# A change to a kernel

A Trainium2 kernel in Tile for eight cores. Each change is traced through the code before it is run; then its result is given, and at the end why.

## The inputs

From the reference program:

~~~python
D_MODEL = 1024
BATCH = 1
SEQ = 512
DEPTH = 1
SSD_EXPAND = 2
D_INNER = SSD_EXPAND * D_MODEL
SSD_HEAD_DIM = 64
SSD_HEADS = D_INNER // SSD_HEAD_DIM
SSD_GROUPS = 8
SSD_STATE = 128
SSD_CONV = 5
SSD_CHUNK = 128
CONV_DIM = D_INNER + 2 * SSD_GROUPS * SSD_STATE
ATTN_HEAD_DIM = 64
ATTN_Q_HEADS = D_MODEL // ATTN_HEAD_DIM
ATTN_KV_HEADS = 4
ATTN_WIDTH = ATTN_Q_HEADS * ATTN_HEAD_DIM
KV_WIDTH = ATTN_KV_HEADS * ATTN_HEAD_DIM
WINDOW = 128
BLOCK = 128
N_BUCKETS = 32
MAX_DISTANCE = 128
D_FF = 4 * D_MODEL
EPS = 1e-6
IN_SPLITS = (D_INNER, CONV_DIM, 2 * SSD_HEADS, ATTN_WIDTH, KV_WIDTH, KV_WIDTH, 2 * D_MODEL)
N_IN = sum(IN_SPLITS)
kernel_name = 'hybrid_ssd_swa_encoder'
_drawn_inputs = setup_float32
def setup_float32(seed: int = 0) -> dict:
    key = jax.random.key(0)
    ks = jax.random.split(key, 24)
    f32 = jnp.float32
    nrm = lambda k, shape, s: jax.random.normal(k, shape, f32) * s
    gain = lambda k, shape: 1.0 + 0.05 * jax.random.normal(k, shape, f32)
    dt0 = jnp.exp(jax.random.uniform(ks[10], (DEPTH, 2, SSD_HEADS), f32, math.log(1e-3), math.log(1e-1)))
    return {
        'x': jax.random.normal(ks[0], (BATCH, SEQ, D_MODEL), f32),
        'pre_mix_norm': gain(ks[1], (DEPTH, D_MODEL)),
        'w_in': nrm(ks[2], (DEPTH, D_MODEL, N_IN), D_MODEL ** -0.5),
        'b_gate': nrm(ks[3], (DEPTH, 2 * D_MODEL), 0.1),
        'conv_w': nrm(ks[4], (DEPTH, SSD_CONV, 1, CONV_DIM), SSD_CONV ** -0.5),
        'conv_b': nrm(ks[5], (DEPTH, CONV_DIM), 0.02),
        'dt_bias': dt0 + jnp.log(-jnp.expm1(-dt0)),
        'a_log': jnp.log(jax.random.uniform(ks[6], (DEPTH, 2, SSD_HEADS), f32, 1.0, 16.0)),
        'd_skip': gain(ks[7], (DEPTH, SSD_HEADS)),
        'ssd_norm': gain(ks[8], (DEPTH, D_INNER)),
        'w_ssd_out': nrm(ks[9], (DEPTH, D_INNER, D_MODEL), D_INNER ** -0.5),
        'attn_sink': nrm(ks[11], (DEPTH, ATTN_Q_HEADS), 0.5),
        'rel_bias_table': nrm(ks[12], (N_BUCKETS, ATTN_Q_HEADS), 0.5),
        'w_attn_out': nrm(ks[13], (DEPTH, ATTN_WIDTH, D_MODEL), ATTN_WIDTH ** -0.5),
        'w_o': nrm(ks[14], (DEPTH, D_MODEL, D_MODEL), D_MODEL ** -0.5),
        'post_mix_norm': gain(ks[15], (DEPTH, D_MODEL)),
        'pre_mlp_norm': gain(ks[16], (DEPTH, D_MODEL)),
        'w_mlp_in': nrm(ks[17], (DEPTH, D_MODEL, D_FF), D_MODEL ** -0.5),
        'w_mlp_out': nrm(ks[18], (DEPTH, D_FF, D_MODEL), D_FF ** -0.5),
        'post_mlp_norm': gain(ks[19], (DEPTH, D_MODEL)),
    }
def setup_float32(seed=0):
    import zlib
    import numpy as np
    out = dict(_drawn_inputs(seed))
    spreads = {}
    factors = {'d_skip': 3.011, 'attn_sink': 8.0, 'conv_b': 2.76}
    for name, (base, spread) in spreads.items():
        noise = np.random.default_rng([zlib.crc32(name.encode()), seed]).standard_normal(out[name].shape)
        drawn = base * np.exp(spread * noise) if base else spread * noise
        out[name] = __import__('jax').numpy.asarray(drawn.astype(out[name].dtype))
    for name, factor in factors.items():
        out[name] = (out[name] * factor).astype(out[name].dtype)
    return out
def setup_inputs():
    return {k: jnp.asarray(v).astype(jnp.bfloat16) for k, v in setup_float32(0).items()}
~~~

## The kernel

This version passes the check below.

~~~python
from concourse import mybir
import concourse.bass as bass
import numpy as np
import ml_dtypes
BF = mybir.dt.bfloat16
F32 = mybir.dt.float32
OP = mybir.AluOpType
AF = mybir.ActivationFunctionType
AX = mybir.AxisListType
ALL = ("core_a", "core_b", "hbm")
NEG = -1e30
EPS = 1e-6
W_X, W_B, W_C, W_DT, W_Q, W_K, W_V, W_G = 2048, 4096, 5120, 6144, 6208, 7232, 7488, 7744
BUCKET_START = [0, 1, 2, 3, 4, 5, 6, 7, 8, 12, 16, 23, 32, 46, 64, 91]
def input_shard_spec():
    return {
        "ssd_norm": (None, ALL),
        "d_skip": (None, ALL),
        "rel_bias_table": (None, ALL),
        "attn_sink": (None, ALL),
        "dt_bias": (None, None, ALL),
        "a_log": (None, None, ALL),
    }
def _constants():
    i = np.arange(128)
    ident = np.eye(128)
    upper = (i[:, None] <= i[None, :]).astype(np.float64)
    lower = (i[:, None] >= i[None, :]).astype(np.float64)
    mask_f = np.where(i[None, :] >= i[:, None], 0.0, NEG)
    mask_b = np.where(i[None, :] <= i[:, None], 0.0, NEG)
    ones = np.ones((128, 128))
    sel = np.zeros((128, 8, 128))
    for dh in range(8):
        sel[dh, dh, :] = 1.0
        sel[8 + dh, dh, :] = 1.0
    ind = np.zeros((8, 4, 128))
    for hl in range(2):
        for c in range(4):
            ind[hl * 4 + c, c, :] = 1.0
    hot = np.zeros((128, 512))
    for m in range(511):
        rel = m - 255
        n = abs(rel)
        if n > 128:
            hot[32, m] = NEG
        else:
            b = max(k for k in range(16) if BUCKET_START[k] <= n)
            hot[b + (16 if rel > 0 else 0), m] = 1.0
    bf = lambda a: np.ascontiguousarray(a).astype(ml_dtypes.bfloat16)
    return (bf(np.concatenate([ident, upper, lower, mask_f, mask_b], 1)), bf(sel[0:16].reshape(16, -1)),
            bf(ind.reshape(8, -1)), bf(hot[0:33]))
def kernel(tc, ins, outs):
    nc = tc.nc
    V, S, G, T = nc.vector, nc.scalar, nc.gpsimd, nc.tensor
    GROUP = [list(range(8))]
    pid = nc.partition_id()
    cdram, sdram, idram, hdram = (nc.inline_tensor(c, name="const%d" % i) for i, c in enumerate(_constants()))
    x = ins["x"][0]
    w_in = ins["w_in"][0].rearrange("(k p) c -> p k c", p=128)
    with tc.sbuf_pool(name="sb", bufs=1) as sb, \
            tc.sbuf_pool(name="wk", bufs=2) as wk, \
            tc.psum_pool(name="pm", bufs=3) as pm, \
            tc.psum_pool(name="pt", bufs=2) as pt, \
            tc.psum_pool(name="pa", bufs=3) as pa, \
            tc.tile_pool(name="dr", bufs=1, space=bass.MemoryType.DRAM) as dr:
        def mm(shape=(128, 512), dt=F32):
            return pm.tile(list(shape), dt, name="mm")
        def tp(shape):
            t_ = pt.tile([128, 1024], BF, name="tp")
            n = int(np.prod(shape[1:]))
            v = t_[0:shape[0], 0:n]
            return v if len(shape) == 2 else v.rearrange("p (a b) -> p a b", a=shape[1])
        def at():
            return pa.tile([128, 512], F32, name="at")
        eps = sb.tile([128, 1], F32, name="eps")
        V.memset(eps[:], EPS)
        sched = tc.manual_schedule(engines={mybir.EngineType.Activation, mybir.EngineType.PE})
        sched.__enter__()
        warm = sb.tile([128, 512], BF, name="warm", tag="sq")
        V.memset(warm[:], 0.0)
        wps = at()
        for i in range(8):
            T.matmul(wps[:], warm[:, 0:128], warm[:], start=True, stop=True)
        xh = sb.tile([128, 2, 4, 1024], BF, name="xh", tag="a16")
        xt = xh[:, 0]
        for t in range(4):
            nc.sync.dma_start(out=xt[:, t, :], in_=x[t * 128:(t + 1) * 128, :])
        cst = sb.tile([128, 640], BF, name="cst")
        S.dma_start(out=cst[:, 0:128], in_=cdram[:, 0:128])
        S.preload_act_table_set("natural_log_exp_and_others")
        ident, upper, lower, mask_f, mask_b = (cst[:, 128 * n:128 * n + 128] for n in range(5))
        def rows(ap, k):
            return ap.rearrange("(k p) -> k p", k=k)
        g1r = sb.tile([8, 128], BF, name="g1r")
        S.dma_start(out=g1r[:], in_=rows(ins["pre_mix_norm"][0], 8))
        tab = sb.tile([64, 2], BF, name="tab")
        G.memset(tab[32:33, :], 1.0)
        S.dma_start(out=tab[0:32, :], in_=ins["rel_bias_table"][:, :])
        hot = sb.tile([33, 512], BF, name="hot")
        S.dma_start(out=hot[:], in_=hdram[:, :])
        small = sb.tile([128, 16], BF, name="small")
        m8 = sb.tile([128, 4, 8, 128], BF, name="m8", tag="m8")
        sel0, selb, wq = m8[:, 0], m8[:, 1], m8[:, 2]
        wkk = m8[:, 3].rearrange("p k (a f) -> p k a f", a=2)
        csr = sb.tile([128, 512], BF, name="csr", tag="csr")
        for t_ in (csr, sel0, selb):
            V.memset(t_[:] if t_ is csr else t_, 0.0)
        prow = sb.tile([32, 128], BF, name="prow")
        G.memset(prow[:], 0.0)
        cw = ins["conv_w"][0, :, 0, :]
        cb = ins["conv_b"][0]
        ch_off = [pid * 256, pid * 256 + 128, pid * 128 + 2048, pid * 128 + 3072]
        for t in range(4):
            G.dma_start(out=prow[5 * t:5 * t + 5, :], in_=cw[:, bass.ds(ch_off[t], 128)])
        G.dma_start(out=prow[20:22, :], in_=rows(cb[bass.ds(pid * 256, 256)], 2))
        G.dma_start(out=prow[22:24, :], in_=cb[2048:4096].rearrange("(h c) -> h c", h=2)[:, bass.ds(pid * 128, 128)])
        G.dma_start(out=prow[24:26, :], in_=rows(ins["ssd_norm"][0], 2))
        G.dma_start(out=prow[26:28, :], in_=rows(ins["b_gate"][0][bass.ds(pid * 256, 256)], 2))
        dsk = sb.tile([128, 4], BF, name="dsk")
        G.dma_start(out=dsk[:], in_=ins["d_skip"][0:1, :].broadcast_to([128, 4]))
        snk = sb.tile([128, 2], BF, name="snk")
        G.dma_start(out=snk[:], in_=ins["attn_sink"][0:1, :].broadcast_to([128, 2]))
        xo = sb.tile([64, 1024], BF, name="xo", tag="sq")
        G.dma_start(out=xo[:], in_=x[bass.ds(pid * 64, 64), :])
        prow2 = sb.tile([24, 128], BF, name="prow2")
        for n, nm in enumerate(("post_mix_norm", "pre_mlp_norm", "post_mlp_norm")):
            G.dma_start(out=prow2[8 * n:8 * n + 8, :], in_=rows(ins[nm][0], 8))
        wxz = sb.tile([128, 8, 512], BF, name="wxz", tag="wxz")
        wgb = sb.tile([128, 8, 512], BF, name="wgb", tag="wgb")
        wvd = sb.tile([128, 8, 72], BF, name="wvd")
        kvh = pid // 2
        def wload(out, col, n):
            nc.sync.dma_start(out=out, in_=w_in[:, :, bass.ds(col, n)])
        for d in range(2):
            wload(wvd[:, :, 64 + 4 * d:68 + 4 * d], pid * 4 + (W_DT + 32 * d), 4)
        wload(wvd[:, :, 0:64], kvh * 64 + W_V, 64)
        nc.sync.dma_start(out=small[:, 0:8].rearrange("p (d r) -> p d r", d=2), in_=ins["dt_bias"][0].unsqueeze(0).broadcast_to([128, 2, 4]))
        nc.sync.dma_start(out=small[:, 8:16].rearrange("p (d r) -> p d r", d=2), in_=ins["a_log"][0].unsqueeze(0).broadcast_to([128, 2, 4]))
        wload(wgb[:, :, 0:128], pid * 128 + W_B, 128)
        nc.sync.dma_start(out=cst[:, 128:], in_=cdram[:, 128:])
        wload(wgb[:, :, 128:256], pid * 128 + W_C, 128)
        for t_ in (sel0, selb):
            nc.sync.dma_start(out=t_[0:16].rearrange("p a b -> p (a b)"), in_=sdram[:, :])
        nc.sync.dma_start(out=csr[32:40, :], in_=idram[:, :])
        wload(wxz[:, :, 0:256], pid * 256 + W_X, 256)
        wload(wq, pid * 128 + W_Q, 128)
        wload(wkk[:, :, 0, :], kvh * 64 + W_K, 64)
        tabb = sb.tile([64, 2, 128], BF, name="tabb")
        V.tensor_copy(tabb[0:33], tab[0:33, :].unsqueeze(2).broadcast_to([33, 2, 128]))
        scr = dr.tile([2, 128, 512], BF, name="scr")
        vec = sb.tile([128, 2, 512], BF, name="vec", tag="v2")
        bias = sb.tile([128, 2, 386], BF, name="bias")
        def bulk(out, name, k0, c0=0, c1=1024):
            k = out.shape[1]
            return nc.sync.dma_start(out=out, in_=ins[name][0].rearrange("(k p) c -> p k c", p=128)[:, k0:k0 + k, c0:c1])
        def behind(inst, *after):
            for a_ in after:
                tc.add_manual_dep(inst.ins, a_.ins.name, mybir.DependencyInfo(mybir.DependencyClass.Sync, mybir.DependencyReason.DATA), reason="load after exchange")
        w1_home = ["w1a", "w1e", "cv", "m8", "wxz", "hT", "wgb", "Es"]
        w2_home = ["ecs", "hx", "wa0", "wa1", "ws0", "ws1", "ws2", "ws3"]
        w1, w2 = [], []
        def load_w1(i):
            w = sb.tile([128, 8, 512], BF, name="w1_%d" % i, tag=w1_home[i])
            i_ = bulk(w[:], "w_mlp_in", 0, 512 * i, 512 * i + 512)
            w1.append(w)
            return i_
        def load_w2(i):
            w = sb.tile([128, 4, 1024], BF, name="w2_%d" % i, tag=w2_home[i])
            i_ = bulk(w[:], "w_mlp_out", 4 * i)
            w2.append(w)
            return i_
        ones = sb.tile([128, 3, 128], BF, name="ones")
        for n, val in enumerate((1.0, 1.0 / 256, 1.0 / 1024)):
            G.memset(ones[:, n], val)
        ones1, ones256, ones1024 = (ones[:, n] for n in range(3))
        ss = sb.tile([128, 4], F32, name="ss")
        rs = sb.tile([128, 4], F32, name="rs")
        lnv = sb.tile([128, 4], F32, name="lnv")
        hT = sb.tile([128, 8, 512], BF, name="hT", tag="hT")
        g1f = sb.tile([128, 8], F32, name="g1f")
        junk = sb.tile([128, 2, 1024], BF, name="junk", tag="z4")
        with tc.high_priority(), tc.manual_schedule(engines={mybir.EngineType.DVE}):
            bank = lambda: pa.tile([128, 4, 256], BF, name="at")
            hp = [[mm((128, 4, 256), BF), mm((128, 4, 256), BF)], [mm((128, 4, 256), BF), bank()]]
            def evac(k, h, on_act):
                src, dst, g = hp[h][k // 4][:, k % 4, :], hT[:, k, 256 * h:256 * h + 256], g1f[:, k:k + 1]
                if on_act:
                    S.activation(dst, src, AF.Copy, scale=g)
                else:
                    V.tensor_scalar(out=dst, in0=src, scalar1=g, scalar2=None, op0=OP.mult)
            def square(t):
                if t % 2 == 0:
                    S.activation(junk[:, 0], xt[:, t, :], AF.Square, accum_out=ss[:, t:t + 1])
                else:
                    V.scalar_tensor_tensor(out=junk[:, 1], in0=xt[:, t, :], scalar=1.0, in1=xt[:, t, :],
                                           op0=OP.mult, op1=OP.mult, accum_out=ss[:, t:t + 1])
            def scale(t):
                S.activation(lnv[:, t:t + 1], ss[:, t:t + 1], AF.Ln, bias=eps[:], scale=1.0 / 1024)
                S.activation(rs[:, t:t + 1], lnv[:, t:t + 1], AF.Exp, scale=-0.5)
                V.tensor_scalar(out=xh[:, 1, t], in0=xt[:, t, :], scalar1=rs[:, t:t + 1], scalar2=None, op0=OP.mult)
            def turn(t, dummies=0):
                for k in range(8):
                    T.transpose(hp[t // 2][k // 4][:, k % 4, (t % 2) * 128:(t % 2) * 128 + 128], xh[:, 1, t, k * 128:(k + 1) * 128], ident)
                for _ in range(dummies):
                    T.matmul(wps[:], warm[:, 0:128], warm[:], start=True, stop=True)
            gps = tp([128, 8])
            T.transpose(gps, g1r[:], ident[0:8, 0:8])
            square(0)
            square(1)
            V.tensor_copy(g1f[:], gps)
            scale(0)
            scale(1)
            square(2)
            square(3)
            turn(0)
            turn(1)
            scale(2)
            turn(2, 2)
            scale(3)
            turn(3, 2)
            for k in range(8):
                evac(k, 0, k in (0, 2, 4, 6, 7))
            for k in range(8):
                evac(k, 1, k in (2, 6))
        class Proj:
            def __init__(self, lhs, done):
                self.lhs, self.done, self.k = lhs, done, 0
            def run(self, n=8):
                if self.k == 0:
                    self.ps = mm()
                for _ in range(n):
                    k = self.k
                    T.matmul(self.ps[:], self.lhs(k), hT[:, k, :], start=k == 0, stop=k == 7)
                    self.k += 1
                if self.k == 8:
                    self.done(self.ps)
        vps = mm((128, 4, 128))
        for t in range(4):
            for k in range(8):
                T.matmul(vps[:, t, 0:72], hT[:, k, t * 128:(t + 1) * 128], wvd[:, k, :], start=k == 0, stop=k == 7)
        vt = sb.tile([128, 4, 64], BF, name="vt")
        S.copy(vt[:], vps[:, :, 0:64])
        cvb = sb.tile([128, 4, 516 + 640], BF, name="cvb", tag="cv")
        dg = cvb[:, :, 516:].rearrange("p t (k c) -> p t k c", k=5)
        ucv = cvb[:, :, 0:516]
        G.memset(ucv[:, :, 0:2], 0.0)
        G.memset(ucv[:, :, 514:516], 0.0)
        conv_lhs = [lambda k: wxz[:, k, 0:128], lambda k: wxz[:, k, 128:256], lambda k: wgb[:, k, 0:128], lambda k: wgb[:, k, 128:256]]
        def to_ucv(t, eng):
            def f(ps):
                eng(ucv[:, t, 2:514], ps[:])
            return f
        px = [Proj(conv_lhs[t], to_ucv(t, V.tensor_copy)) for t in range(4)]
        qk = sb.tile([128, 2, 512], BF, name="qk", tag="x2")
        qT, kT = qk[:, 0], qk[:, 1]
        pq = Proj(lambda k: wq[:, k, :], lambda ps: V.tensor_scalar(out=qT, in0=ps[:], scalar1=0.125, scalar2=None, op0=OP.mult))
        V.tensor_copy(wkk[:, :, 1, :], wkk[:, :, 0, :])
        pk = Proj(lambda k: wkk[:, k, :, :].rearrange("p a b -> p (a b)"), lambda ps: V.tensor_copy(kT, ps[:]))
        zr = sb.tile([128, 4, 512], BF, name="zr", tag="z4")[:, 0:2]
        pz = [Proj(lambda k, t=t: wxz[:, k, 256 + t * 128:384 + t * 128], lambda ps, t=t: S.copy(zr[:, t], ps[:])) for t in range(2)]
        gps_ = {}
        pg_ = [Proj(lambda k, t=t: wgb[:, k, 256 + t * 128:384 + t * 128], lambda ps, t=t: gps_.__setitem__(t, ps)) for t in range(2)]
        def sm(name, dt=F32, shape=(128, 4, 8)):
            return sb.tile(list(shape), dt, name=name)
        hp_ = tc.high_priority()
        hp_.__enter__()
        dtr, dta, dte, dtl, dtv = sm("dtr"), sm("dta"), sm("dte"), sm("dtl"), sm("dtv")
        V.tensor_tensor(out=dtr[:], in0=vps[:, :, 64:72], in1=small[:, 0:8].unsqueeze(1).broadcast_to([128, 4, 8]), op=OP.add)
        V.scalar_tensor_tensor(out=dta[:], in0=dtr[:], scalar=-1.0, in1=dtr[:], op0=OP.mult, op1=OP.min)
        S.activation(dte[:], dta[:], AF.Exp)
        S.activation(dtl[:], dte[:], AF.Ln, bias=1.0)
        V.scalar_tensor_tensor(out=dtv[:], in0=dtr[:], scalar=0.0, in1=dtl[:], op0=OP.max, op1=OP.add)
        ea = sm("ea", F32, (128, 8))
        S.activation(ea[:], small[:, 8:16], AF.Exp)
        av, ah, al = sm("av"), sm("ah", BF), sm("al", BF)
        V.scalar_tensor_tensor(out=av[:], in0=dtv[:], scalar=-1.0, in1=ea[:].unsqueeze(1).broadcast_to([128, 4, 8]), op0=OP.mult, op1=OP.mult)
        V.tensor_copy(ah[:], av[:])
        V.tensor_tensor(out=al[:], in0=av[:], in1=ah[:], op=OP.subtract)
        dtm, lndt = sm("dtm"), sm("lndt")
        V.tensor_scalar(out=dtm[:], in0=dtv[:], scalar1=1e-18, scalar2=None, op0=OP.max)
        S.activation(lndt[:], dtm[:], AF.Ln)
        hp_.__exit__(None, None, None)
        px[2].run(4)
        pps = tp([128, 32])
        T.transpose(pps, prow[:], ident[0:32, 0:32])
        pf = sb.tile([128, 32], F32, name="pf")
        V.tensor_copy(pf[:], pps)
        CW, CB_, NW, BG, G2, G3, G4 = 0, 20, 24, 26, 0, 8, 16
        for t in range(4):
            for k in range(5):
                if t < 2:
                    G.tensor_scalar(out=dg[:, t, k, :], in0=ident, scalar1=pf[:, 5 * t + k:5 * t + k + 1], scalar2=None, op0=OP.mult)
                else:
                    S.activation(dg[:, t, k, :], ident, AF.Copy, scale=pf[:, 5 * t + k:5 * t + k + 1])
        dgd = sb.tile([128, 2, 128], BF, name="dgd")
        bgh = sb.tile([128, 2], F32, name="bgh")
        V.tensor_scalar(out=bgh[:], in0=pf[:, BG:BG + 2], scalar1=0.5, scalar2=None, op0=OP.mult)
        dskf = sb.tile([128, 2], F32, name="dskf")
        for j in range(2):
            V.tensor_copy(dskf[64 * j:64 * j + 64, :], dsk[64 * j:64 * j + 64, :].rearrange("p (h j) -> p h j", j=2)[:, :, j])
        for q in range(2):
            S.activation(dgd[:, q, :], ident, AF.Copy, scale=dskf[:, q:q + 1])
        px[2].run(4)
        px[3].run(4)
        for a in range(2):
            bps = at()
            T.matmul(bps[:], tabb[0:33, a, :], hot[:], start=True, stop=True)
            S.copy(vec[:, a, :], bps[:])
            nc.sync.dma_start(out=scr[a], in_=vec[:, a, :])
        wload(wxz[:, :, 256:512], pid * 256, 256)
        for a in range(2):
            flat = scr[a].flatten()
            nc.sync.dma_start(out=bias[:, a, 1:385],
                        in_=flat[127:127 + 128 * 511].rearrange("(p f) -> p f", f=511)[:, 0:384])
            V.tensor_copy(bias[:, a, 0:1], snk[:, a:a + 1])
            V.tensor_copy(bias[:, a, 385:386], snk[:, a:a + 1])
        wload(wgb[:, :, 256:512], pid * 256 + W_G, 256)
        wao = [sb.tile([128, 4, 1024], BF, name="wao%d" % i, tag="wa%d" % i) for i in range(2)]
        wso = [sb.tile([128, 4, 1024], BF, name="wso%d" % i, tag="ws%d" % i) for i in range(4)]
        for i in range(2):
            bulk(wao[i][:], "w_attn_out", 4 * i)
        for i in range(4):
            bulk(wso[i][:], "w_ssd_out", 4 * i)
        wo = sb.tile([128, 8, 1024], BF, name="wo", tag="a16")
        bulk(wo[:], "w_o", 0)
        load_w1(0)
        load_w1(1)
        csp = mm((128, 2, 4, 8))
        for d, tri in ((0, upper), (1, lower)):
            for n, src in enumerate((ah, al)):
                T.matmul(csp[:, 0, :, 4 * d:4 * d + 4], tri, src[:, :, 4 * d:4 * d + 4], start=n == 0, stop=n == 1)
        for n, src in enumerate((ah, al)):
            T.matmul(csp[:, 1], ones1, src[:], start=n == 0, stop=n == 1)
        hp_ = tc.high_priority()
        hp_.__enter__()
        cs = sm("cs", F32, (128, 2, 4, 8))
        V.tensor_copy(cs[:], csp[:])
        cshl = sm("cshl", BF, (128, 4, 16))
        V.tensor_copy(cshl[:, :, 0:8], cs[:, 0])
        V.tensor_tensor(out=cshl[:, :, 8:16], in0=cs[:, 0], in1=cshl[:, :, 0:8], op=OP.subtract)
        sbias, bhl = sm("sbias"), sm("bhl", BF, (128, 8, 2, 4))
        V.tensor_tensor(out=sbias[:], in0=lndt[:], in1=cs[:, 0], op=OP.subtract)
        sbv = sbias[:].rearrange("p c d -> p d c")
        V.tensor_copy(bhl[:, :, 0], sbv)
        V.tensor_tensor(out=bhl[:, :, 1], in0=sbv, in1=bhl[:, :, 0], op=OP.subtract)
        wsum, wexp, dec = sm("wsum"), sm("wexp", BF), sm("dec")
        V.tensor_tensor(out=wsum[:], in0=sbias[:], in1=cs[:, 1], op=OP.add)
        S.activation(wexp[:], wsum[:], AF.Exp)
        S.activation(dec[:], cs[:, 1], AF.Exp)
        hp_.__exit__(None, None, None)
        px[3].run(4)
        px[0].run(8)
        hp_ = tc.high_priority()
        hp_.__enter__()
        crp = tp([16, 4, 128])
        for c in range(4):
            T.transpose(crp[:, c, :], cshl[:, c, :], ident)
        V.tensor_copy(csr[0:16, :], crp.rearrange("p a b -> p (a b)"))
        brp = tp([40, 8, 128])
        for dh in range(8):
            T.transpose(brp[32:40, dh, :], bhl[:, dh].rearrange("p a b -> p (a b)"), ident)
        V.tensor_copy(selb[32:40], brp[32:40])
        hp_.__exit__(None, None, None)
        Es = sb.tile([128, 8, 512], BF, name="Es", tag="Es")
        ecs = sb.tile([128, 8, 512], BF, name="ecs", tag="ecs")[:, :, 0:384]
        def decay(dh):
            d = dh // 4
            lo = 128 if d == 0 else 0
            ep, dp = at(), at()
            T.matmul(ep[:, 0:384], sel0[:, dh, :], csr[:, lo:lo + 384], start=True, stop=True)
            T.matmul(dp[:], selb[:, dh, :], csr[:], start=True, stop=False)
            T.matmul(dp[:].rearrange("p (c l) -> p c l", c=4), ident,
                     (mask_f if d == 0 else mask_b).unsqueeze(1).broadcast_to([128, 4, 128]), start=False, stop=True)
            S.activation(ecs[:, dh, :], ep[:, 0:384], AF.Exp)
            S.activation(Es[:, dh, :], dp[:], AF.Exp)
            if d == 1:
                G.tensor_tensor(out=Es[:, dh - 4, :], in0=Es[:, dh - 4, :], in1=Es[:, dh, :], op=OP.add)
        def conv(t):
            cps = mm()
            for k in range(5):
                T.matmul(cps[:], dg[:, t, k, :], ucv[:, t, k:k + 512], start=k == 0, stop=k == 4)
            return lambda: S.activation(xc[:, t, :], cps[:], AF.Silu, bias=pf[:, CB_ + t:CB_ + t + 1])
        xc = sb.tile([128, 4, 512], BF, name="xc")
        decay(0)
        px[1].run(4)
        decay(4)
        px[1].run(4)
        decay(1)
        pq.run(4)
        decay(5)
        pq.run(4)
        decay(2)
        pk.run(4)
        decay(6)
        pk.run(4)
        decay(3)
        silu_b = conv(2)
        decay(7)
        silu_c = conv(3)
        silu_b()
        silu_c()
        conv(0)()
        conv(1)()
        S.preload_act_table_set("natural_log_exp_and_others")
        sendA = sb.tile([128, 8, 3, 64], BF, name="sendA")
        xtok = sb.tile([128, 4, 3, 128], BF, name="xtok")
        hx = sb.tile([128, 2, 2, 4, 256], BF, name="hx", tag="hx")
        xw = hx[:, 0].rearrange("p d c (r f) -> p c d r f", f=64)
        hst = hx[:, 1]
        cbs = sb.tile([128, 512], BF, name="cbs", tag="cbs")
        def token_major(c):
            xp = tp([128, 3, 128])
            for t in range(3):
                T.transpose(xp[:, t, :], xc[:, t, c * 128:(c + 1) * 128], ident)
            V.tensor_copy(xtok[:, c], xp)
            for d in range(2):
                if (d == 0 and c == 3) or (d == 1 and c == 0):
                    continue
                G.tensor_tensor(out=xw[:, c, d], in0=xtok[:, c, 0:2, :].rearrange("p a (b f) -> p (a b) f", b=2),
                                in1=wexp[:, c, 4 * d:4 * d + 4].unsqueeze(2).broadcast_to([128, 4, 64]), op=OP.mult)
        def state(d, n):
            c = ([0, 1, 2] if d == 0 else [3, 2, 1])[n]
            nxt = 1 if d == 0 else -1
            sp = mm((128, 256))
            T.matmul(sp[:], xtok[:, c, 2, :], xw[:, c, d].rearrange("p a b -> p (a b)"), start=True, stop=True)
            if n == 0:
                V.tensor_copy(hst[:, d, c + nxt, :], sp[:])
            else:
                tmp = wk.tile([128, 256], F32, name="stmp")
                V.tensor_tensor(out=tmp[:].rearrange("p (a b) -> p a b", a=4),
                                in0=hst[:, d, c, :].rearrange("p (a b) -> p a b", a=4),
                                in1=dec[:, c, 4 * d:4 * d + 4].unsqueeze(2).broadcast_to([128, 4, 64]), op=OP.mult)
                V.tensor_tensor(out=hst[:, d, c + nxt, :], in0=sp[:], in1=tmp[:], op=OP.add)
        def scores(b):
            k0, k1 = max(b - 1, 0), min(b + 1, 3)
            nk = k1 - k0 + 1
            lo = 129 if b == 0 else 0
            wd = nk * 128 + 1
            q0 = 0 if b == 0 else 1
            sp = [at(), at()]
            for a in range(2):
                T.matmul(sp[a][:, 0:wd], ident, bias[:, a, lo:lo + wd], start=True, stop=False)
            for a in range(2):
                T.matmul(sp[a][:, q0:q0 + nk * 128], qT[64 * a:64 * a + 64, b * 128:(b + 1) * 128],
                         kT[64 * a:64 * a + 64, k0 * 128:(k1 + 1) * 128], start=False, stop=True)
            nm = wk.tile([128, 2], F32, name="nm")
            for a in range(2):
                V.tensor_reduce(out=nm[:, a:a + 1], in_=sp[a][:, 0:wd], axis=AX.X, op=OP.max, negate=True)
            p = wk.tile([128, 2, 385], BF, name="p")
            den = wk.tile([128, 2], F32, name="den")
            for a in range(2):
                S.activation(p[:, a, 0:wd], sp[a][:, 0:wd], AF.Exp, bias=nm[:, a:a + 1], accum_out=den[:, a:a + 1])
            return b, p, den, k0, nk, q0
        def turned(b, p, den, k0, nk, q0):
            pT = wk.tile([128, 2, 3, 128], BF, name="pT")
            for a in range(2):
                pp = tp([128, 3, 128])
                for k in range(nk):
                    T.transpose(pp[:, k, :], p[:, a, q0 + k * 128:q0 + (k + 1) * 128], ident)
                V.tensor_copy(pT[:, a, 0:nk, :], pp[:, 0:nk, :])
            return b, pT, den, k0, nk
        def values(b, pT, den, k0, nk):
            rv = wk.tile([128, 2], F32, name="rv")
            V.reciprocal(rv[:], den[:])
            po = mm((128, 2, 64))
            for a in range(2):
                for k in range(nk):
                    T.matmul(po[:, a, :], pT[:, a, k, :], vt[:, k0 + k, :], start=k == 0, stop=k == nk - 1)
            on = wk.tile([128, 2, 64], BF, name="on")
            V.tensor_tensor(out=on[:], in0=po[:], in1=rv[:].unsqueeze(2).broadcast_to([128, 2, 64]), op=OP.mult)
            return b, on
        def back(b, on):
            oT = tp([128, 128])
            T.transpose(oT, on[:].rearrange("p a f -> p (a f)"), ident)
            V.tensor_copy(sendA[:, 2 * b:2 * b + 2, 0, :], oT.rearrange("p (s f) -> p s f", s=2))
        sc0 = scores(0)
        cbp = mm((128, 4, 128))
        for c in range(4):
            T.matmul(cbp[:, c, :], xc[:, 2, c * 128:(c + 1) * 128], xc[:, 3, c * 128:(c + 1) * 128], start=True, stop=True)
        V.tensor_copy(cbs[:], cbp[:].rearrange("p a b -> p (a b)"))
        token_major(0)
        token_major(3)
        sc1 = scores(1)
        token_major(1)
        token_major(2)
        for r in range(4):
            for d in range(2):
                dh = 4 * d + r
                lo = 128 if d == 0 else 0
                (V if d == 0 else G).tensor_tensor(out=ecs[:, dh, :], in0=xc[:, 3, lo:lo + 384], in1=ecs[:, dh, :], op=OP.mult)
            V.tensor_tensor(out=Es[:, r, :], in0=Es[:, r, :], in1=cbs[:], op=OP.mult)
        cwt, Ms = ecs, Es
        pz[0].run(8)
        t0 = turned(*sc0)
        pz[1].run(8)
        load_w1(2)
        load_w1(3)
        load_w1(4)
        state(0, 0)
        state(1, 0)
        v0 = values(*t0)
        sc2 = scores(2)
        t1 = turned(*sc1)
        state(0, 1)
        state(1, 1)
        back(*v0)
        v1 = values(*t1)
        sc3 = scores(3)
        pg_[0].run(4)
        t2_ = turned(*sc2)
        pg_[0].run(4)
        state(0, 2)
        state(1, 2)
        back(*v1)
        v2 = values(*t2_)
        pg_[1].run(4)
        t3_ = turned(*sc3)
        pg_[1].run(4)
        back(*v2)
        back(*values(*t3_))
        xop = tp([128, 8, 64])
        for k in range(8):
            T.transpose(xop[:, k, :], xo[:, k * 128:(k + 1) * 128], ident[0:64, 0:64])
        xoT = sb.tile([128, 8, 64], BF, name="xoT")
        V.tensor_copy(xoT[:], xop[:])
        pps2 = tp([128, 24])
        T.transpose(pps2[:], prow2[:], ident[0:24, 0:24])
        pg = sb.tile([128, 24], F32, name="pg")
        V.tensor_copy(pg[:], pps2[:])
        zs = sb.tile([128, 2, 512], BF, name="zs")
        for t in range(2):
            S.activation(zs[:, t, :], zr[:, t, :], AF.Silu)
        for t in range(2):
            S.activation(sendA[:, :, 1 + t, :], gps_[t][:].rearrange("p (s f) -> p s f", s=8), AF.Tanh,
                         bias=bgh[:, t:t + 1], scale=0.5)
        S.preload_act_table_set("natural_log_exp_and_others")
        u2 = sb.tile([128, 2, 512], BF, name="u2", tag="v2")
        sq = sb.tile([128, 2, 512], BF, name="sq", tag="sq")
        for q in range(2):
            yp = mm()
            T.matmul(yp[:], dgd[:, q, :], xc[:, q, :], start=True, stop=False)
            for c in range(4):
                for j in range(2):
                    r = 2 * q + j
                    terms = [(xtok[:, c, q, 64 * j:64 * j + 64], Ms[:, r, c * 128:(c + 1) * 128])]
                    if c > 0:
                        terms.append((hst[:, 0, c, 64 * r:64 * r + 64], cwt[:, r, (c - 1) * 128:c * 128]))
                    if c < 3:
                        terms.append((hst[:, 1, c, 64 * r:64 * r + 64], cwt[:, 4 + r, c * 128:(c + 1) * 128]))
                    for n, (l, rr) in enumerate(terms):
                        T.matmul(yp[64 * j:64 * j + 64, c * 128:(c + 1) * 128], l, rr, start=False,
                                 stop=c == 3 and n == len(terms) - 1)
            V.tensor_tensor(out=u2[:, q, :], in0=yp[:], in1=zs[:, q, :], op=OP.mult)
            S.activation(sq[:, q, :], u2[:, q, :], AF.Square)
        u3 = sb.tile([128, 2, 512], BF, name="u3", tag="f0")
        for q in range(2):
            V.tensor_scalar(out=u3[:, q, :], in0=u2[:, q, :], scalar1=pf[:, NW + q:NW + q + 1], scalar2=None, op0=OP.mult)
        vp = mm()
        for q in range(2):
            T.matmul(vp[:], ones256, sq[:, q, :], start=q == 0, stop=q == 1)
        yl = sb.tile([128, 512], F32, name="yl", tag="f1")
        yr = sb.tile([128, 512], BF, name="yr", tag="yr")
        S.activation(yl[:], vp[:], AF.Ln, bias=eps[:])
        S.activation(yr[:], yl[:], AF.Exp, scale=-0.5)
        sendY = sb.tile([128, 8, 2, 64], BF, name="sendY")
        for q in range(2):
            V.tensor_tensor(out=sendY[:, :, q, :], in0=u3[:, q, :].rearrange("p (s f) -> p s f", s=8),
                            in1=yr[:].rearrange("p (s f) -> p s f", s=8), op=OP.mult)
        recvA = sb.tile([128, 8, 3, 64], BF, name="recvA")
        recvY = sb.tile([128, 8, 2, 64], BF, name="recvY")
        def a2a(dst, src):
            with tc.collective(replica_groups=GROUP, shared_outs=[dst], sems=1) as cc:
                (rsem,) = cc.sems
                inc = cc.remote_dma_broadcast_einops(dst, src, remote_sem=rsem, rearrange="R p S f -> S p R f")
                cc.wait_inc(rsem, inc, acquire=[dst])
        def fl(t):
            return t[:].rearrange("p s a f -> p s (a f)")
        a2a(fl(recvA), fl(sendA))
        a2a(fl(recvY), fl(sendY))
        pat = mm((128, 8, 64))
        first = None
        for j in range(8):
            for k in range(8):
                m_ = T.matmul(pat[:, j, :], wao[k // 4][:, k % 4, j * 128:(j + 1) * 128], recvA[:, k, 0, :], start=k == 0, stop=k == 7)
                first = m_ if (j, k) == (0, 0) else first
        ga = sb.tile([128, 8, 64], F32, name="ga", tag="f0")
        V.scalar_tensor_tensor(out=ga[:].rearrange("p (r a) f -> p r (a f)", a=2), in0=recvA[:, 4:8, 1:3, :].rearrange("p r a f -> p r (a f)"), scalar=1.0,
                               in1=pat[:].rearrange("p (r a) f -> p r (a f)", a=2), op0=OP.add, op1=OP.mult)
        behind(load_w1(5), first)
        pss = mm((128, 8, 64))
        first = None
        for j in range(8):
            for k in range(16):
                m_ = T.matmul(pss[:, j, :], wso[k // 4][:, k % 4, j * 128:(j + 1) * 128], recvY[:, k // 2, k % 2, :], start=k == 0, stop=k == 15)
                first = m_ if (j, k) == (0, 0) else first
        behind(load_w1(6), first)
        behind(load_w1(7), first)
        for i in range(4):
            behind(load_w2(i), first)
        for i in range(4, 8):
            load_w2(i)
        gs = sb.tile([128, 8, 64], F32, name="gs", tag="f1")
        V.scalar_tensor_tensor(out=gs[:].rearrange("p (r a) f -> p r (a f)", a=2), in0=recvA[:, 0:4, 1:3, :].rearrange("p r a f -> p r (a f)"), scalar=1.0,
                               in1=pss[:].rearrange("p (r a) f -> p r (a f)", a=2), op0=OP.add, op1=OP.mult)
        mT = sb.tile([128, 8, 64], BF, name="mT", tag="cbs")
        V.tensor_tensor(out=mT[:], in0=gs[:], in1=ga[:], op=OP.add)
        pmx = mm((128, 8, 64))
        for j in range(8):
            for k in range(8):
                T.matmul(pmx[:, j, :], wo[:, k, j * 128:(j + 1) * 128], mT[:, k, :], start=k == 0, stop=k == 7)
        def gbc(off):
            return pg[:, off:off + 8].unsqueeze(2).broadcast_to([128, 8, 64])
        def rms(src, scale, name):
            q = sb.tile([128, 8, 64], BF, name=name + "q", tag="nq")
            S.activation(q[:], src, AF.Square, scale=scale)
            vps = mm((128, 64))
            for j in range(8):
                T.matmul(vps[:], ones1024, q[:, j, :], start=j == 0, stop=j == 7)
            l = sb.tile([128, 64], F32, name=name + "l")
            rr = sb.tile([128, 64], F32, name=name + "r")
            S.activation(l[:], vps[:], AF.Ln, bias=eps[:])
            S.activation(rr[:], l[:], AF.Exp, scale=-0.5)
            return rr[:].unsqueeze(1).broadcast_to([128, 8, 64])
        g2h = sb.tile([128, 8], F32, name="g2h")
        V.tensor_scalar(out=g2h[:], in0=pg[:, G2:G2 + 8], scalar1=0.5, scalar2=None, op0=OP.mult)
        r2 = rms(pmx[:], 0.5, "n2")
        t2 = sb.tile([128, 8, 64], F32, name="t2", tag="f0")
        V.tensor_tensor(out=t2[:], in0=pmx[:], in1=g2h[:].unsqueeze(2).broadcast_to([128, 8, 64]), op=OP.mult)
        V.tensor_tensor(out=t2[:], in0=t2[:], in1=r2, op=OP.mult)
        x2 = sb.tile([128, 8, 64], F32, name="x2", tag="x2")
        V.tensor_tensor(out=x2[:], in0=t2[:], in1=xoT[:], op=OP.add)
        r3 = rms(x2[:], 1.0, "n3")
        t3 = sb.tile([128, 8, 64], F32, name="t3", tag="f1")
        V.tensor_tensor(out=t3[:], in0=x2[:], in1=gbc(G3), op=OP.mult)
        h2 = sb.tile([128, 512], BF, name="h2", tag="yr")
        V.tensor_tensor(out=h2[:].rearrange("p (j f) -> p j f", j=8), in0=t3[:], in1=r3, op=OP.mult)
        h2v = h2[:].rearrange("p (j f) -> p j f", j=8)
        hid = sb.tile([128, 32, 64], BF, name="hid", tag="z4")
        for q in range(4):
            ps = mm((128, 8, 64))
            for f in range(8 * q, 8 * q + 8):
                for k in range(8):
                    T.matmul(ps[:, f % 8, :], w1[f // 4][:, k, (f % 4) * 128:(f % 4) * 128 + 128], h2v[:, k, :],
                             start=k == 0, stop=k == 7)
            rl = wk.tile([128, 8, 64], BF, name="rl", tag="u")
            S.activation(rl[:], ps[:], AF.Relu)
            V.tensor_tensor(out=hid[:, 8 * q:8 * q + 8, :], in0=rl[:], in1=rl[:], op=OP.mult)
        zt = sb.tile([1, 128], BF, name="zt")
        G.memset(zt[:], 0.0)
        pf2 = mm((128, 8, 64))
        T.matmul(pf2[:].rearrange("p a b -> p (a b)"), zt[:], hid[0:1, 0:8, :].rearrange("p a b -> p (a b)"), start=True, stop=False)
        for f in range(32):
            for j in range(8):
                T.matmul(pf2[:, j, :], w2[f // 4][:, f % 4, j * 128:(j + 1) * 128], hid[:, f, :], start=False, stop=f == 31 and j == 7)
        pfv = pf2[:]
        r4 = rms(pfv, 1.0, "n4")
        t4 = sb.tile([128, 8, 64], F32, name="t4", tag="f0")
        V.tensor_tensor(out=t4[:], in0=pfv, in1=gbc(G4), op=OP.mult)
        V.tensor_tensor(out=t4[:], in0=t4[:], in1=r4, op=OP.mult)
        o = sb.tile([128, 8, 64], BF, name="o", tag="csr")
        V.tensor_tensor(out=o[:], in0=t4[:], in1=x2[:], op=OP.add)
        op_ = tp([128, 4, 128])
        o2 = sb.tile([128, 4, 2, 64], BF, name="o2", tag="cbs")
        V.tensor_copy(o2[:], o[:].rearrange("p (b a) f -> p a b f", b=2))
        for a in range(4):
            T.transpose(op_[:, a, :], o2[:, a].rearrange("p b f -> p (b f)"), ident)
        ot = sb.tile([128, 512], BF, name="ot", tag="yr")
        V.tensor_copy(ot[:], op_[:].rearrange("p a b -> p (a b)"))
        oall = sb.tile([128, 8, 512], BF, name="oall", tag="w1a")
        with tc.collective(replica_groups=GROUP, shared_outs=[oall[:]], sems=1) as cc:
            (rsem,) = cc.sems
            inc = cc.remote_dma_broadcast_einops(oall[:], ot[:], remote_sem=rsem, repeat="R p f -> S p R f")
            cc.wait_inc(rsem, inc, acquire=[oall[:]])
        dst = outs[0][0].rearrange("(r t) (b f) -> b t r f", t=64, b=2)
        nc.sync.dma_start(out=dst[0], in_=oall[0:64])
        S.dma_start(out=dst[1], in_=oall[64:128])
        sched.__exit__(None, None, None)
~~~

## The check

Each version is built for the chip and then run in the instruction-level simulator with its race detector on. The run must end, and the outputs must be finite and agree with the reference within bounds. A version can fail by a data race, a semaphore race, a deadlock, NaN or inf, wrong values, a read of memory that it has not written, or a refusal by the build. The simulator fills memory that was never written with NaN and refuses most reads of bytes that still belong to an earlier tile. Tile gives a tile its slot at its first write; tiles of one tag take their slots in the order in which the code first writes them, while other ready work may be reordered; a deadlock over slots is found when the kernel is built.

## Change 1, to the kernel above

~~~diff
--- before.py
+++ after.py
@@ -72,6 +72,8 @@
             return v if len(shape) == 2 else v.rearrange("p (a b) -> p a b", a=shape[1])
         def at():
             return pa.tile([128, 512], F32, name="at")
+        zt = sb.tile([1, 128], BF, name="zt")
+        G.memset(zt[:], 0.0)
         eps = sb.tile([128, 1], F32, name="eps")
         V.memset(eps[:], EPS)
         sched = tc.manual_schedule(engines={mybir.EngineType.Activation, mybir.EngineType.PE})
@@ -159,11 +161,10 @@
         w1_home = ["w1a", "w1e", "cv", "m8", "wxz", "hT", "wgb", "Es"]
         w2_home = ["ecs", "hx", "wa0", "wa1", "ws0", "ws1", "ws2", "ws3"]
         w1, w2 = [], []
-        def load_w1(i):
-            w = sb.tile([128, 8, 512], BF, name="w1_%d" % i, tag=w1_home[i])
-            i_ = bulk(w[:], "w_mlp_in", 0, 512 * i, 512 * i + 512)
-            w1.append(w)
-            return i_
+        def load_w1(i, k0=0, k1=8):
+            if k0 == 0:
+                w1.append(sb.tile([128, 8, 512], BF, name="w1_%d" % i, tag=w1_home[i]))
+            return bulk(w1[i][:, k0:k1, :], "w_mlp_in", k0, 512 * i, 512 * i + 512)
         def load_w2(i):
             w = sb.tile([128, 4, 1024], BF, name="w2_%d" % i, tag=w2_home[i])
             i_ = bulk(w[:], "w_mlp_out", 4 * i)
@@ -569,99 +570,132 @@
         recvA = sb.tile([128, 8, 3, 64], BF, name="recvA")
         recvY = sb.tile([128, 8, 2, 64], BF, name="recvY")
         def a2a(dst, src):
-            with tc.collective(replica_groups=GROUP, shared_outs=[dst], sems=1) as cc:
-                (rsem,) = cc.sems
-                inc = cc.remote_dma_broadcast_einops(dst, src, remote_sem=rsem, rearrange="R p S f -> S p R f")
+            with tc.collective(replica_groups=GROUP, shared_outs=[dst], sems=2) as cc:
+                rsem, lsem = cc.sems
+                inc = cc.remote_dma_broadcast_einops(dst, src, remote_sem=rsem, local_sem=lsem, rearrange="R p S f -> S p R f")
+                sent = cc.last_trigger
                 cc.wait_inc(rsem, inc, acquire=[dst])
+            return sent
         def fl(t):
             return t[:].rearrange("p s a f -> p s (a f)")
-        a2a(fl(recvA), fl(sendA))
-        a2a(fl(recvY), fl(sendY))
+        sent = a2a(fl(recvA), fl(sendA))
+        behind(load_w1(5), sent)
+        w1_6 = load_w1(6, 0, 4)
+        behind(w1_6, sent)
+        sent = a2a(fl(recvY), fl(sendY))
+        behind(load_w1(6, 4, 8), sent)
+        behind(load_w1(7), sent)
+        for i in range(4):
+            behind(load_w2(i), sent)
+        def gbc(off):
+            return pg[:, off:off + 8].unsqueeze(2).broadcast_to([128, 8, 64])
+        def fill(n):
+            ps = at()
+            for _ in range(n):
+                T.matmul(ps[:], ident, cst[:, 0:512], start=True, stop=True)
+        def zero(ps):
+            T.matmul(ps, zt[:], cst[0:1, 0:int(np.prod(ps.shape[1:]))], start=True, stop=False)
+        def gated(out, rank0, n, ps):
+            V.scalar_tensor_tensor(out=out.rearrange("p (r a) f -> p r (a f)", a=2), in0=recvA[:, rank0:rank0 + n, 1:3, :].rearrange("p r a f -> p r (a f)"),
+                                   scalar=1.0, in1=ps.rearrange("p (r a) f -> p r (a f)", a=2), op0=OP.add, op1=OP.mult)
+        g2h = sb.tile([128, 8], F32, name="g2h")
+        V.tensor_scalar(out=g2h[:], in0=pg[:, G2:G2 + 8], scalar1=0.5, scalar2=None, op0=OP.mult)
+        g23 = sb.tile([128, 8], F32, name="g23")
+        V.tensor_tensor(out=g23[:], in0=g2h[:], in1=pg[:, G3:G3 + 8], op=OP.mult)
+        xog = sb.tile([128, 8, 64], BF, name="xog", tag="cbs")
+        G.tensor_tensor(out=xog[:], in0=xoT[:], in1=gbc(G3), op=OP.mult)
         pat = mm((128, 8, 64))
-        first = None
         for j in range(8):
             for k in range(8):
-                m_ = T.matmul(pat[:, j, :], wao[k // 4][:, k % 4, j * 128:(j + 1) * 128], recvA[:, k, 0, :], start=k == 0, stop=k == 7)
-                first = m_ if (j, k) == (0, 0) else first
-        ga = sb.tile([128, 8, 64], F32, name="ga", tag="f0")
-        V.scalar_tensor_tensor(out=ga[:].rearrange("p (r a) f -> p r (a f)", a=2), in0=recvA[:, 4:8, 1:3, :].rearrange("p r a f -> p r (a f)"), scalar=1.0,
-                               in1=pat[:].rearrange("p (r a) f -> p r (a f)", a=2), op0=OP.add, op1=OP.mult)
-        behind(load_w1(5), first)
-        pss = mm((128, 8, 64))
-        first = None
-        for j in range(8):
-            for k in range(16):
-                m_ = T.matmul(pss[:, j, :], wso[k // 4][:, k % 4, j * 128:(j + 1) * 128], recvY[:, k // 2, k % 2, :], start=k == 0, stop=k == 15)
-                first = m_ if (j, k) == (0, 0) else first
-        behind(load_w1(6), first)
-        behind(load_w1(7), first)
-        for i in range(4):
-            behind(load_w2(i), first)
+                T.matmul(pat[:, j, :], wao[k // 4][:, k % 4, j * 128:(j + 1) * 128], recvA[:, k, 0, :], start=k == 0, stop=k == 7)
+        fill(2)
+        ga = sb.tile([128, 8, 64], BF, name="ga", tag="f0")
+        gated(ga[:], 4, 4, pat[:])
+        pmx = [mm((128, 4, 64)), mm((128, 4, 64))]
+        def mix(src, k0, k1, j0, j1, last):
+            for j in range(j0, j1):
+                for k in range(k0, k1):
+                    T.matmul(pmx[j // 4][:, j % 4, :], wo[:, k, j * 128:(j + 1) * 128], src[:, k, :], start=False,
+                             stop=last and k == k1 - 1 and j % 4 == 3)
+        for h in range(2):
+            zero(pmx[h][:].rearrange("p a b -> p (a b)"))
+        mix(ga, 0, 8, 0, 8, False)
+        fill(3)
+        gs = sb.tile([128, 8, 64], BF, name="gs", tag="f1")
+        for h in range(2):
+            pss = at()[:, 0:256].rearrange("p (j f) -> p j f", f=64)
+            for j in range(4):
+                for k in range(16):
+                    T.matmul(pss[:, j, :], wso[k // 4][:, k % 4, (4 * h + j) * 128:(4 * h + j + 1) * 128],
+                             recvY[:, k // 2, k % 2, :], start=k == 0, stop=k == 15)
+            gated(gs[:, 4 * h:4 * h + 4, :], 2 * h, 2, pss)
         for i in range(4, 8):
             load_w2(i)
-        gs = sb.tile([128, 8, 64], F32, name="gs", tag="f1")
-        V.scalar_tensor_tensor(out=gs[:].rearrange("p (r a) f -> p r (a f)", a=2), in0=recvA[:, 0:4, 1:3, :].rearrange("p r a f -> p r (a f)"), scalar=1.0,
-                               in1=pss[:].rearrange("p (r a) f -> p r (a f)", a=2), op0=OP.add, op1=OP.mult)
-        mT = sb.tile([128, 8, 64], BF, name="mT", tag="cbs")
-        V.tensor_tensor(out=mT[:], in0=gs[:], in1=ga[:], op=OP.add)
-        pmx = mm((128, 8, 64))
-        for j in range(8):
-            for k in range(8):
-                T.matmul(pmx[:, j, :], wo[:, k, j * 128:(j + 1) * 128], mT[:, k, :], start=k == 0, stop=k == 7)
-        def gbc(off):
-            return pg[:, off:off + 8].unsqueeze(2).broadcast_to([128, 8, 64])
-        def rms(src, scale, name):
+        mix(gs, 0, 4, 0, 8, False)
+        fill(2)
+        mix(gs, 4, 8, 0, 8, True)
+        def rms(srcs, scale, name, rdt=F32, fills=0):
             q = sb.tile([128, 8, 64], BF, name=name + "q", tag="nq")
-            S.activation(q[:], src, AF.Square, scale=scale)
-            vps = mm((128, 64))
+            n = 8 // len(srcs)
+            for i, src in enumerate(srcs):
+                S.activation(q[:, n * i:n * i + n, :], src, AF.Square, scale=scale)
+            vps = at()[:, 0:64]
             for j in range(8):
-                T.matmul(vps[:], ones1024, q[:, j, :], start=j == 0, stop=j == 7)
+                T.matmul(vps, ones1024, q[:, j, :], start=j == 0, stop=j == 7)
+            fill(fills)
             l = sb.tile([128, 64], F32, name=name + "l")
-            rr = sb.tile([128, 64], F32, name=name + "r")
-            S.activation(l[:], vps[:], AF.Ln, bias=eps[:])
+            rr = sb.tile([128, 64], rdt, name=name + "r")
+            S.activation(l[:], vps, AF.Ln, bias=eps[:])
             S.activation(rr[:], l[:], AF.Exp, scale=-0.5)
             return rr[:].unsqueeze(1).broadcast_to([128, 8, 64])
-        g2h = sb.tile([128, 8], F32, name="g2h")
-        V.tensor_scalar(out=g2h[:], in0=pg[:, G2:G2 + 8], scalar1=0.5, scalar2=None, op0=OP.mult)
-        r2 = rms(pmx[:], 0.5, "n2")
-        t2 = sb.tile([128, 8, 64], F32, name="t2", tag="f0")
-        V.tensor_tensor(out=t2[:], in0=pmx[:], in1=g2h[:].unsqueeze(2).broadcast_to([128, 8, 64]), op=OP.mult)
+        fill(3)
+        r2 = rms([pmx[0][:], pmx[1][:]], 0.5, "n2", BF, 7)
+        tg = sb.tile([128, 8, 64], BF, name="tg", tag="f0")
+        for h in range(2):
+            V.tensor_tensor(out=tg[:, 4 * h:4 * h + 4, :], in0=pmx[h][:], in1=g23[:, 4 * h:4 * h + 4].unsqueeze(2).broadcast_to([128, 4, 64]), op=OP.mult)
+        V.tensor_tensor(out=tg[:], in0=tg[:], in1=r2, op=OP.mult)
+        h2v = sb.tile([128, 8, 64], BF, name="h2", tag="yr")
+        V.tensor_tensor(out=h2v[:], in0=tg[:], in1=xog[:], op=OP.add)
+        t2 = sb.tile([128, 8, 64], F32, name="t2", tag="v2")
+        for h in range(2):
+            V.tensor_tensor(out=t2[:, 4 * h:4 * h + 4, :], in0=pmx[h][:], in1=g2h[:, 4 * h:4 * h + 4].unsqueeze(2).broadcast_to([128, 4, 64]), op=OP.mult)
         V.tensor_tensor(out=t2[:], in0=t2[:], in1=r2, op=OP.mult)
         x2 = sb.tile([128, 8, 64], F32, name="x2", tag="x2")
         V.tensor_tensor(out=x2[:], in0=t2[:], in1=xoT[:], op=OP.add)
-        r3 = rms(x2[:], 1.0, "n3")
-        t3 = sb.tile([128, 8, 64], F32, name="t3", tag="f1")
-        V.tensor_tensor(out=t3[:], in0=x2[:], in1=gbc(G3), op=OP.mult)
-        h2 = sb.tile([128, 512], BF, name="h2", tag="yr")
-        V.tensor_tensor(out=h2[:].rearrange("p (j f) -> p j f", j=8), in0=t3[:], in1=r3, op=OP.mult)
-        h2v = h2[:].rearrange("p (j f) -> p j f", j=8)
         hid = sb.tile([128, 32, 64], BF, name="hid", tag="z4")
-        for q in range(4):
+        def up(q):
             ps = mm((128, 8, 64))
             for f in range(8 * q, 8 * q + 8):
                 for k in range(8):
                     T.matmul(ps[:, f % 8, :], w1[f // 4][:, k, (f % 4) * 128:(f % 4) * 128 + 128], h2v[:, k, :],
                              start=k == 0, stop=k == 7)
+            return ps
+        def act(q, ps):
             rl = wk.tile([128, 8, 64], BF, name="rl", tag="u")
-            S.activation(rl[:], ps[:], AF.Relu)
-            V.tensor_tensor(out=hid[:, 8 * q:8 * q + 8, :], in0=rl[:], in1=rl[:], op=OP.mult)
-        zt = sb.tile([1, 128], BF, name="zt")
-        G.memset(zt[:], 0.0)
+            V.scalar_tensor_tensor(out=rl[:], in0=ps[:], scalar=0.0, in1=r3, op0=OP.max, op1=OP.mult)
+            S.activation(hid[:, 8 * q:8 * q + 8, :], rl[:], AF.Square)
+        ps0 = up(0)
+        ps1 = up(1)
+        r3 = rms([x2[:]], 1.0, "n3")
+        act(0, ps0)
+        act(1, ps1)
+        act(2, up(2))
+        act(3, up(3))
         pf2 = mm((128, 8, 64))
-        T.matmul(pf2[:].rearrange("p a b -> p (a b)"), zt[:], hid[0:1, 0:8, :].rearrange("p a b -> p (a b)"), start=True, stop=False)
+        zero(pf2[:].rearrange("p a b -> p (a b)"))
         for f in range(32):
             for j in range(8):
                 T.matmul(pf2[:, j, :], w2[f // 4][:, f % 4, j * 128:(j + 1) * 128], hid[:, f, :], start=False, stop=f == 31 and j == 7)
         pfv = pf2[:]
-        r4 = rms(pfv, 1.0, "n4")
+        fill(3)
+        r4 = rms([pfv], 1.0, "n4", F32, 12)
         t4 = sb.tile([128, 8, 64], F32, name="t4", tag="f0")
         V.tensor_tensor(out=t4[:], in0=pfv, in1=gbc(G4), op=OP.mult)
         V.tensor_tensor(out=t4[:], in0=t4[:], in1=r4, op=OP.mult)
-        o = sb.tile([128, 8, 64], BF, name="o", tag="csr")
-        V.tensor_tensor(out=o[:], in0=t4[:], in1=x2[:], op=OP.add)
+        o2 = sb.tile([128, 4, 2, 64], BF, name="o2", tag="csr")
+        V.tensor_tensor(out=o2[:].rearrange("p a b f -> p b a f"), in0=t4[:].rearrange("p (b a) f -> p b a f", b=2),
+                        in1=x2[:].rearrange("p (b a) f -> p b a f", b=2), op=OP.add)
         op_ = tp([128, 4, 128])
-        o2 = sb.tile([128, 4, 2, 64], BF, name="o2", tag="cbs")
-        V.tensor_copy(o2[:], o[:].rearrange("p (b a) f -> p a b f", b=2))
         for a in range(4):
             T.transpose(op_[:, a, :], o2[:, a].rearrange("p b f -> p (b f)"), ident)
         ot = sb.tile([128, 512], BF, name="ot", tag="yr")
~~~

### Trace

1. Hunks in order.
 - `zt` [1,128] and its memset move to the top.
 - `load_w1` takes `k0, k1`, and the tile is made only at `k0 == 0`.
 - `a2a` uses `sems=2`, passes `local_sem=lsem` and returns `cc.last_trigger`.
 - `load_w1(5..7)` and `load_w2(0..3)` are issued before the `pat` matmuls and tied to `sent`.
 - New helpers `fill`, `zero` and `gated`; new tiles `g23` and `xog` (tag cbs).
 - `pmx` becomes two `mm()` banks that accumulate `wo·ga + wo·gs`; `pss` becomes two `at()` halves. `mT` is gone.
 - `rms` takes a list, an output dtype and fills; its PSUM tile comes from `pa`.
 - `h2` is `tg + xog`; r3 is applied after the up projection. `t2` goes to tag v2.
 - `o` is dropped; `o2` (tag csr) is written directly.

2. `zt`. `G.memset(zt[:], 0.0)` runs before its readers. `zero` multiplies `zt[:]` (K=1, M=128) by `cst[0:1, 0:n]`, with n=256 for pmx and 512 for pf2. Can row 0 of `cst` hold inf? Columns 0:384 hold 0 or 1. Columns 384:512 are row 0 of mask_f, where `i[None,:] >= 0` always holds, so they are 0. The product is 0. Both parts of `cst` are loaded early by DMA. Closed.

3. `load_w1`. The list holds 0..4 when `load_w1(5)` appends index 5. `load_w1(6, 0, 4)` appends index 6 and writes k 0:4; `load_w1(6, 4, 8)` writes `w1[6][:, 4:8, :]` from source rows k 4:8, since `out.shape[1]` is 4. Then 7 is appended. All of w1[6] is written before `up(3)` reads it (f=24..27). Tags: hT's last readers are the `pg_` projections, wgb's likewise, and Es is last read by the yp matmuls. All of these precede the new points in the code.

4. `load_w2(2)` and `load_w2(3)` use tags "wa0" and "wa1", whose earlier tiles `wao[0]` and `wao[1]` are read by the `pat` loop that now comes later in the code. Does the load overwrite weights, or lock up? The tile gets its slot at its first write, and a release depends on all accessors, the pat matmuls included. So each load on the SP queue waits for the last pat matmul that reads its tag's earlier tile: j=7, k=3 for `wao[0]` and j=7, k=7 for `wao[1]`. Does pat need anything behind that load? It needs `wao`, loaded long before, and `recvA`, which comes through the collective. SP is not under the manual schedule (Activation and PE are), and no SP instruction that pat needs is issued later. There is a wait but no cycle. The w2 tiles 0 and 1 (ecs, hx) wait for the yp matmuls, which sendY needs anyway.

5. Semaphores of `a2a`. Before: one semaphore, with `wait_inc(rsem, inc, acquire=[dst])`. Now `lsem` counts the local side and nothing printed waits on it. Can a wait meet wrong increments? The only wait is still on rsem. Does anything need the local completion? sendA and sendY have their own slots and are written by no later line, so a slow source read harms nothing. What the collective's exit does with an unwaited second semaphore, and what `last_trigger` returns, are not printed; the Trainium skill does not say. This stays the main residual risk. `behind(..., sent)` makes each load wait on the trigger, which depends on sendA or sendY but on none of those weights. No cycle.

6. PSUM pool pm (3 slots): pat, pmx[0], pmx[1], then ps0, ps1, up(2), up(3), pf2. Earlier holders, the two `gps_`, yp and vp, are read out before. ps0 takes pat's slot, free after `gated(ga)`. ps1 needs pmx[0] free: its readers are the n2 Square, tg and t2. These need the pmx matmuls, which precede up(0) on PE. up(2) takes pmx[1]'s slot, also free after t2. up(3) needs ps0 read by act(0), which needs r3; r3's vps matmuls come after up(1) and before up(2) on PE, in `pa`. No cycle.

7. Pool pa (3 slots): fill(2), fill(3), pss h=0, pss h=1, fill(2), fill(3), vps, fill(7), and so on. A fill has no reader and frees when PE finishes. The pss halves free after `gated` on DVE. While Ln reads vps, the fill holds another bank. fill's values include -1e30, which is finite, and `ident` times them stays finite.

8. Accumulation in pmx. The Trainium skill's PSUM page says a first_mm matmul clears the written bits of the whole bank and sets those of its output. Does `start=False` for each j then add correctly? `zero(pmx[h])` covers columns 0:256 on 128 partitions, writes 0 and sets the bits. Trips: j=0,k=0 with ga adds to 0; j=3,k=7 adds; j=4 goes to pmx[1]. gs k 0..3, then 4..7, add; stop falls at j=3 and j=7 with k=7. No second start enters either bank. In pss, each j starts after the previous j has finished, so a cleared bit does no harm to finished data.

9. `gated` shapes. ga: out [128,4,128], recvA ranks 4:8, ps [128,4,128]. gs with h=1: out slice 4:8 becomes [128,2,128], ranks 2:4, pss [128,2,128]. Column j maps to rank j//2 as before. DVE takes one PSUM tensor input, in1. The legal limit of one holds.

10. Algebra. wo(gs+ga) is split linearly. tg = pmx·0.5·g2·g3·r2 and xog = x·g3, so h2 = x2·g3. r3 is positive and per token (free dim f, equal on all partitions because `ones1024` sums them). `act` computes max(ps,0)·r3, then Square, equal to relu(r3·ps)². The extra bf16 rounding (r2, ga, gs, tg, xog) is of order 0.4% per operation, beside roundings already present. x2 stays F32, though its r2 is now bf16.

11. Tags. v2: vec, u2, t2 are 2 KiB each. f0: u3, ga, tg, t4; ga is freed by its mix before tg, and tg by h2. f1: yl, gs. yr: yr, h2, ot. cbs: cbs, xog (1 KiB). csr: csr, o2 (1 KiB). None grows; g23 adds a few bytes. xog runs on GpSimd with SBUF operands only.

12. `o2`. The output view is [128,2,4,64] with three free dims, and t4 and x2 have the same shape. Does tensor_tensor take that? The Trainium skill's DVE page on scalar operands gives its layout as three 3-D patterns, which the three free dims fit. Element (a,b) receives block b·4+a, as the removed copy did.

13. Weighing. Slots, banks, accumulation and algebra close. The riskiest new access is w2_2 over wao[0], closed by the release that waits for the pat matmuls. The unwaited lsem rests on unseen code and names no certain fault. The forecast is a pass, with a semaphore complaint as the likeliest way to fail.

Verdict before the run: it passes the check (chance of passing: 66 in 100).

### Result

The version failed with a semaphore race.

~~~text
concourse.bass_interp.WorkerRaceCondition: Worker process crashed during simulation: 1 (exit code 1), 2 (exit code 1), 3 (exit code 1), 4 (exit code 1), 5 (exit code 1), 6 (exit code 1), 7 (exit code 1), 8 (exit code 1)
Worker 1 raised bass_rust.SemaphoreRace: Pool (I-3586) clears semaphore 102:collective_1_88 from 16 to 0 but is not ordered after these increments of it, which may then land after it:
Pool (I-957) (incremented it to 16)
(The other workers' errors are in this exception's `raised`, and on stderr.)
~~~

## Trying a fix

Step 5 names the unwaited `lsem`: semaphore 102, likely one call's `lsem`, takes its 16 at Pool I-957, and Pool I-3586 clears it unordered. `local_sem=lsem` set this off in both `a2a` calls. Announcing 16 with `acquire_for_writing=[src]` inside `a2a` supplies the missing final wait before that clear, covering both calls together.

~~~diff
--- before.py
+++ after.py
@@ -576,4 +576,5 @@
                 sent = cc.last_trigger
                 cc.wait_inc(rsem, inc, acquire=[dst])
+                cc.wait_inc(lsem, 16, acquire_for_writing=[src])
             return sent
         def fl(t):
~~~

Every announced count is waited for at the end of the kernel, so the clear of each `lsem` then follows its 16 increments. Neither `sendA` nor `sendY` is written again, so the announcement holds no later write of them, and it likely closes no cycle. No memory or PSUM is added. The remaining risk is a local total other than 16 or a fault that this first error hid, and a pass is likelier. Chance of passing: 85 in 100.

The patched version passed the check.

The pass confirms that announcing 16 on `lsem` in `a2a` clears the reported race and that no other fault shows under the check; the patched version was not run on a chip. It cures the fault: the end of the kernel now waits for the local count before the clear. It keeps the whole change. The one added line serves both calls, so neither was tested alone. No other printed collective has a semaphore without an announced count.

## Why change 1 failed

The end of a Tile kernel waits for every announced count. The new version passes `lsem` as `local_sem` and announces no count on it, so nothing orders the clear at the end after the 16 that the semaphore received, which is what the message reports. Before the change, `sems=1` and the absence of `local_sem` protected these lines. On a chip, the clear comes after the whole MLP and no later line rewrites `sendA` or `sendY`, so the increments have probably landed long before it. Nothing orders them, though, and one that landed after the clear would leave a count on the semaphore. The version was not run on a chip.

The trace in hindsight. Step 5 reached the place but weighed it wrongly. It noted "nothing printed waits on it", then asked "Can a wait meet wrong increments?" and answered "The only wait is still on rsem." A semaphore with no wait can race too, against its own clear. The step's other question, "Does anything need the local completion?", was answered from buffer reuse alone; the reset of the semaphore needs it.

The printed contrast was available. The removed `a2a` paired its single semaphore with one `wait_inc`, and the final `oall` collective still does the same, while the new version has two semaphores and one announcement.

Step 13 then treated `lsem` as a matter of unseen code naming "no certain fault", although it ranked a semaphore complaint as the likeliest failure. The w2 load over `wao[0]`, named there as the riskiest access, did not fail, and the patched version passed with its lines unchanged. The runs showed no second fault.

To carry over. When a change gives a collective another semaphore, check that each semaphore receiving increments has its own `wait_inc` for all that it receives, even when no buffer depends on that count. Unless something else orders it, an unannounced count is left unordered with the clear at the end of the kernel.
